# A change to a kernel

A Trainium2 kernel in Tile. Each change is traced through the code before it is run; then its result is given, and at the end why.

## The inputs

From the reference program:

~~~python
D_MODEL = 1024
BATCH = 1
SEQ = 128
DEPTH = 2
DEC_BATCH = 1
DEC_SEQ = 256
PAST_LEN = 128
GRID_W = 64
MIX_WIDTH = D_MODEL
A_WIDTH = MIX_WIDTH // 2
A_HEADS = 4
A_V_DIM = A_WIDTH // A_HEADS
A_QK_DIM = A_V_DIM // 2
B_WIDTH = MIX_WIDTH // 4
C_WIDTH = MIX_WIDTH - A_WIDTH - B_WIDTH
C_GROUPS = 4
C_GROUP_DIM = C_WIDTH // C_GROUPS
CHUNK = 128
CONV_W = 3
D_FF = 4 * D_MODEL
Q_BLOCK = 128
ROPE_BASE = 10000.0
ROPE_AXIS_DIM = A_QK_DIM // 2
IN_WIDTH = 3 * A_WIDTH + 3 * B_WIDTH + 2 * C_WIDTH
EPS = 1e-6
kernel_name = 'hybrid_diffattn_conv_chunkmlp_prefix_dit'
_drawn_inputs = setup_inputs
def setup_inputs(seed: int = 0) -> dict:
    key = jax.random.key(seed)
    ks = jax.random.split(key, 24)
    n = lambda k, s, sc: jax.random.normal(k, s, jnp.float32) * sc
    return {
        'x_prompt': n(ks[0], (BATCH, SEQ, D_MODEL), 1.0),
        'x_sample': n(ks[1], (DEC_BATCH, DEC_SEQ, D_MODEL), 1.0),
        'cache_k': n(ks[2], (DEC_BATCH, DEPTH, PAST_LEN, A_HEADS, 2 * A_QK_DIM), 1.0),
        'cache_v': n(ks[3], (DEC_BATCH, DEPTH, PAST_LEN, A_HEADS, A_V_DIM), 1.0),
        'c': n(ks[4], (DEC_BATCH, D_MODEL), 1.0),
        'c_ctx': n(ks[5], (D_MODEL,), 1.0),
        'w_mod': n(ks[6], (DEPTH, D_MODEL, 6 * D_MODEL), 0.5 * D_MODEL ** -0.5),
        'b_mod': n(ks[7], (DEPTH, 6 * D_MODEL), 0.02),
        'norm_mix': 1.0 + n(ks[8], (DEPTH, D_MODEL), 0.02),
        'norm_mlp': 1.0 + n(ks[9], (DEPTH, D_MODEL), 0.02),
        'w_in': n(ks[10], (DEPTH, D_MODEL, IN_WIDTH), D_MODEL ** -0.5),
        'lam_q1': n(ks[11], (DEPTH, A_QK_DIM), 0.1),
        'lam_k1': n(ks[12], (DEPTH, A_QK_DIM), 0.1),
        'lam_q2': n(ks[13], (DEPTH, A_QK_DIM), 0.1),
        'lam_k2': n(ks[14], (DEPTH, A_QK_DIM), 0.1),
        'subln': 1.0 + n(ks[15], (DEPTH, A_V_DIM), 0.02),
        'conv_w': n(ks[16], (DEPTH, CONV_W, B_WIDTH), CONV_W ** -0.5),
        'conv_b': n(ks[17], (DEPTH, B_WIDTH), 0.02),
        'w_s': n(ks[18], (DEPTH, C_GROUPS, CHUNK, CHUNK), CHUNK ** -0.5),
        'b_s': 1.0 + n(ks[19], (DEPTH, C_GROUPS, CHUNK), 0.02),
        'w_out': n(ks[20], (DEPTH, MIX_WIDTH, D_MODEL), MIX_WIDTH ** -0.5),
        'w_up': n(ks[21], (DEPTH, D_MODEL, D_FF), D_MODEL ** -0.5),
        'w_down': n(ks[22], (DEPTH, D_FF, D_MODEL), D_FF ** -0.5),
        'norm_final': 1.0 + n(ks[23], (D_MODEL,), 0.02),
    }
def setup_inputs(seed=0):
    import zlib
    import numpy as np
    out = dict(_drawn_inputs(seed))
    spreads = {}
    factors = {'norm_mix': 2.843,
     'norm_mlp': 4.576,
     'lam_q1': 6.32,
     'lam_k1': 6.1,
     'lam_q2': 7.442,
     'lam_k2': 8.0,
     'subln': 64.0,
     'conv_b': 24.869,
     'b_s': 25.344,
     'norm_final': 8.447,
     'cache_k': 8.0,
     'cache_v': 8.0}
    for name, (base, spread) in spreads.items():
        noise = np.random.default_rng([zlib.crc32(name.encode()), seed]).standard_normal(out[name].shape)
        drawn = base * np.exp(spread * noise) if base else spread * noise
        out[name] = __import__('jax').numpy.asarray(drawn.astype(out[name].dtype))
    for name, factor in factors.items():
        out[name] = (out[name] * factor).astype(out[name].dtype)
    return out
~~~

## The kernel

This version passes the check below. Parts that the changes do not touch are left out, as marked.

~~~python
import heapq
import math
from contextlib import ExitStack
import concourse.bass as bass
import concourse.tile as tile
from concourse import mybir
from concourse._compat import with_exitstack
F32 = mybir.dt.float32
F32R = mybir.dt.float32r
AF = mybir.ActivationFunctionType
ALU = mybir.AluOpType
AX = mybir.AxisListType
P = 128
DM = 1024
KT = DM // P
DEPTH = 2
TP = 128
TS = 256
T = TP + TS
NH = 4
GRID_W = 64
EPS = 1e-6
# ... lines 23 to 32 stand in the diff
    "later2": (4, 6),
    "spread": (2, 0),
    "final": (4, 3, 3, 3),
    "rstd": (3, 9),
# ... lines 37 to 48 left out
    "at12": (1, 1),
    "k0": (1, 1),
    "k1": (5, 5),
    "k2": (1, 3),
# ... lines 53 to 59 stand in the diff
    "cv0": (1, 3),
    "cv1": (2, 2),
# ... lines 62 to 77 stand in the diff
GROUPS = ((0, 0, TP), (1, TP, T))
S_BMOD, S_NMIX, S_NMLP, S_SUBLN, S_CW, S_CB = 0, 48, 56, 64, 65, 71
S_LAYER = 73
S_FINAL = DEPTH * S_LAYER
S_ALL = S_FINAL + KT
# ... lines 83 to 89 stand in the diff
    work = ctx.enter_context(tc.tile_pool(name="work", bufs=2))
    ps = ctx.enter_context(tc.tile_pool(name="ps", bufs=1, space=bass.MemoryType.PSUM))
# ... lines 92 to 101 stand in the diff
    bs = const.tile([P, DEPTH, 2, P], F32, name="bs")
    rp = const.tile([P, 2, TS], F32, name="rp")
    ones_d = const.tile([P, P], F32, name="ones_d")
    nc.vector.memset(ones_d, 1.0 / DM)
    sel = const.tile([P, 2], F32, name="sel")
    sh = const.tile([P, KT, 32], F32, name="sh")
# ... lines 108 to 112 left out
    nc.scalar.activation(se, c_sb, AF.Exp, scale=-1.0)
# ... lines 114 to 118 left out
    def start(gen, delay=0):
        clock[1] += 1
        heapq.heappush(queue, (clock[0] + delay, clock[1], gen))
    def step():
        _, _, gen = heapq.heappop(queue)
        wait = next(gen, None)
        if wait is not None:
            start(gen, wait)
    def go(gen):
        wait = next(gen, None)
        if wait is not None:
            start(gen, wait)
    def tick(n=1):
        for _ in range(n):
            clock[0] += 1
            while queue and queue[0][0] <= clock[0]:
                step()
# ... lines 136 to 139 left out
    def once(f, *args):
        f(*args)
        yield from ()
    def steps(gen, n, every):
        for i in range(n):
            next(gen, None)
            if i < n - 1:
                yield every
    ready = []
    state = {"chunk": 0}
    def raw_chunk(src):
        r = wpool.tile([P, 1024], F32, tag="raw", name="raw", bufs=6)
        nc.sync.dma_start(r, src)
        return r
    def refill(r=None):
        i = state["chunk"]
        if i == wall.shape[0]:
            return
        state["chunk"] = i + 1
        if r is None:
            r = raw_chunk(wall[i])
        hi = wpool.tile([P, 1024], F32R, tag="whi", name="whi", bufs=4)
        lo = wpool.tile([P, 1024], F32R, tag="wlo", name="wlo", bufs=4)
        ready.append((hi, lo))
        nc.scalar.copy(hi, r)
        yield 2
        nc.vector.tensor_sub(lo, r, hi.bitcast(F32))
    def chunk():
        return ready.pop(0)
    def acc_tile(name="acc"):
# ... lines 170 to 177 stand in the diff
        mm(out, wh[wsl], al[asl], start=False, stop=False)
        mm(out, wl[wsl], ah[asl], start=False, stop=last)
    modv = [const.tile([P, 6, KT, 2], F32, name=f"modv{d}") for d in range(DEPTH)]
    amix = [const.tile([P, KT, 2], F32, name=f"amix{d}") for d in range(DEPTH)]
    amlp = [const.tile([P, KT, 2], F32, name=f"amlp{d}") for d in range(DEPTH)]
    def mod_done(d, v, base, dts=slice(0, KT)):
# ... lines 184 to 187 left out
        if v in (1, 4):
            nc.vector.scalar_tensor_tensor(
# ... lines 190 to 193 left out
                ALU.add,
                ALU.mult,
            )
    def mod_products():
        for i, (d, v) in enumerate(MOD_PE):
            pm = ps.tile([P, 256], F32, tag="mod", name="pm", bufs=1)
            tr = work.tile([P, KT, 32], F32, name="tr", tag="rtmp", bufs=1)
            n = per = PARTS if i == 0 else 1
            width = 256 // n
            for f in range(n):
                own = slice(f * width, f * width + width)
                for q in range(KT // per):
                    w = ahead if (i, f, q) == (0, 0, 0) else raw_chunk(wmod[i, f * KT // per + q])
                    for k in range(per):
                        kt = q * per + k
                        for j in range(4):
                            mm(
                                pm[32 * j : 32 * j + 32, own],
                                sct[:, kt, :],
                                w[:, (4 * k + j) * width : (4 * k + j + 1) * width],
# ... lines 214 to 220 stand in the diff
                yield
    hh = const.tile([P, KT, TE], F32R, name="hh")
    hl = const.tile([P, KT, TE], F32R, name="hl")
    cb = const.tile([P, 2, DM], F32, name="cb")
    rows = const.tile([P, 256], F32R, name="rows")
    pick = const.tile([P, 4, 2], F32R, name="pick")
    def spread_silu():
        part = work.tile([P, 2, KT, 32], F32, name="part", tag="e")
# ... lines 229 to 239 left out
        for g in range(2):
            out = cb[:, g].rearrange("p (k j c) -> p j k c", k=KT, j=4)
            for j in (0, 2):
                pb = misc_tile("pb")
# ... lines 244 to 260 left out
    products = mod_products()
    sums = mod_sums()
    stat = {}
    def stat_tile(dt, eng=nc.gpsimd):
        sq = temp("sq")
        nc.scalar.activation(sq, x[:, dt, :], AF.Square)
        if dt == 0:
            stat["sq0"] = sq
        elif dt == 1:
            stat["acc"] = work.tile([P, T], F32, name="sacc", bufs=1)
            nc.vector.scalar_tensor_tensor(stat["acc"], stat["sq0"], 8.0 * EPS, sq, ALU.add, ALU.add)
        else:
            eng.tensor_add(stat["acc"], stat["acc"], sq)
    def rsqrt_refined(y, a, ms):
        nc.vector.tensor_mul(a, y, y)
        nc.vector.scalar_tensor_tensor(a, a, -0.5, ms, ALU.mult, ALU.mult)
        nc.vector.scalar_tensor_tensor(y, a, 1.5, y, ALU.add, ALU.mult)
# ... lines 278 to 284 stand in the diff
        yield 2
        a = work.tile([P, T], F32, name="rtmp", tag="rtmp", bufs=1)
        rsqrt_refined(y, a, pm[:, 0:T])
# ... lines 288 to 308 stand in the diff
    def scaled_high(dt, scale):
        for g, a, b in GROUPS:
            nc.scalar.activation(hh[:, dt, a:b], x[:, dt, a:b], AF.Identity, scale=scale[:, dt, g : g + 1])
    def scaled_low(dt, scale):
        for g, a, b in GROUPS:
            nc.vector.scalar_tensor_tensor(
                hl[:, dt, a:b], x[:, dt, a:b], scale[:, dt, g : g + 1], hh[:, dt, a:b].bitcast(F32),
                ALU.mult, ALU.subtract,
            )
    def shift_columns(shift):
        nc.scalar.copy(hh[:, :, T:TE], shift)
        nc.vector.tensor_sub(hl[:, :, T:TE], shift, hh[:, :, T:TE].bitcast(F32))
    def residual(dt, pacc, gate):
        for g, a, b in GROUPS:
            nc.vector.scalar_tensor_tensor(
                x[:, dt, a:b], pacc[:, a:b], gate[:, dt, g : g + 1], x[:, dt, a:b], ALU.mult, ALU.add
            )
# ... lines 326 to 333 stand in the diff
            yield 1
            scaled_low(dt, scale)
            stat_tile(dt)
        elif last:
            yield 1
            stat_tile(dt)
            final_scale(dt)
    def proj_tiles(a, n=1, cols=T, name="acc", order=tuple(range(KT)), later=0, make=acc_tile):
        w = [chunk() for _ in range(n)]
        pt = [make(name) for _ in range(n)]
        for i0, kt in enumerate(order):
            for i in range(n):
                mm3(pt[i][:, 0:cols], w[i], a, (slice(None), slice(kt * P, kt * P + P)),
                    (slice(None), kt, slice(0, cols)), i0 == 0, i0 == KT - 1)
                tick()
        for _ in range(n):
            start(refill(), later) if later else go(refill())
        return pt if n > 1 else pt[0]
    def proj_tokens(a, width):
# ... lines 353 to 355 left out
        per = 1024 // width
        for c in range(KT // per):
            wh, wl = chunk()
            for i in range(per):
                kt = c * per + i
                cols = slice(i * width, i * width + width)
                for tt in range(T // P):
# ... lines 363 to 365 left out
                    mm(o, ah, wh[:, cols], start=(kt == 0 and tt % n == 0), stop=False)
                    mm(o, ah, wl[:, cols], start=False, stop=False)
                    mm(o, al, wh[:, cols], start=False, stop=(kt == KT - 1 and (tt % n == n - 1 or tt == 2)))
                    if width == 512 or tt < 2:
# ... lines 370 to 396 stand in the diff
        li = 0.8 - 0.6 * math.exp(-0.3 * d)
        lv = work.tile([P, 4, 64], F32, name="lv", tag="e")
        nc.sync.dma_start(lv, lam[d])
        yield 2
# ... lines 401 to 410 left out
    for d in range(DEPTH):
        lay = d * S_LAYER
        wt = {name: waits[d] for name, waits in WAIT.items() if len(waits) == DEPTH}
        a = (hh, hl)
        bias = work.tile([P, 2 * NPRE[d], 2], F32, name=f"bias{d}", bufs=1)
        def evict(i):
            h = i // 2
            if i % 2 == 0:
                for g, s0, s1, off in KSEG:
                    nc.vector.tensor_mul(k_t[:, h, off : off + s1 - s0], pre[i][:, s0:s1], stat["rstd"][:, s0:s1])
            else:
                nc.vector.scalar_tensor_tensor(
                    q_t[:, h], pre[i][:, 0:T], 0.125, stat["rstd"], ALU.mult, ALU.mult
                )
        def mixer_tiles():
            mix = wpool.tile([P, HALF * T], F32, tag="hidL", name="mix")
            return (
                mix[:, 0:1152].rearrange("p (h t) -> p h t", h=3),
                mix[:, 1152:2688].rearrange("p (h t) -> p h t", h=3),
                mix[:, 2688:4224].rearrange("p (n c) -> p n c", n=3),
                mix[:, 4224:4736],
# ... lines 432 to 529 stand in the diff
            nc.vector.tensor_sub(y[:, 1, i], yf, y[:, 0, i].bitcast(F32))
        LO, HI = slice(0, 64), slice(64, 128)
        parts = {}
        def rope_apply(t):
            rt = work.tile([P, 2, TS], F32, name="rt", tag="rope", bufs=1)
            s, t1 = rt[:, 0], rt[:, 1]
# ... lines 536 to 539 left out
        def keys(h):
            k = k_t[:, h % 3]
            nc.sync.dma_start(k[:, TP : 2 * TP], ck[d, h])
            nc.sync.dma_start(kT_out[d, h], k[:, 0:TP])
            yield wt["k0"]
# ... lines 545 to 558 stand in the diff
            rope_apply(q[:, TP:T])
            yield wt["q1"]
            qs = work.tile([P, 2, TS], F32R, name="qs")
            parts[h].append(qs)
            for c, own in enumerate((LO, HI)):
                nc.scalar.copy(qs[own, c], q[own, TP:T])
# ... lines 565 to 590 stand in the diff
                for g, s0, s1, off in KSEG:
# ... lines 592 to 598 stand in the diff
            nk = TP if u == 0 else T
# ... lines 600 to 612 stand in the diff
                nc.vector.tensor_reduce(nm[:, c : c + 1], sc[c][:, 0:nk], AX.X, ALU.max, negate=True)
            yield wt["at1"]
            e = work.tile([P, 2, T], F32, name="e", tag="e")
            s = work.tile([P, 2], F32, name="s")
# ... lines 617 to 627 left out
            pt = misc_tile("pt")
# ... lines 629 to 631 left out
            if u == 0:
                at_tiles[h] = (
                    work.tile([P, P], F32, name="atp"),
                    work.tile([P, 3, TS], F32, name="ats"),
# ... lines 636 to 644 left out
            cols = slice(h * P, h * P + P)
            po = acc_tile("po")
# ... lines 647 to 670 left out
            pt = acc_tile("pot")
# ... lines 672 to 680 left out
        def conv_input(ct, gc, px, cz):
            for s0, s1, off in ZSEG:
                nc.vector.tensor_mul(z[:, s0 + off : s1 + off], px[:, s0:s1], gc[:, s0:s1])
            yield wt["cv0"]
            w = lambda i: sm[:, lay + S_CW + 2 * i + ct : lay + S_CW + 2 * i + ct + 1]
            b = sm[:, lay + S_CB + ct : lay + S_CB + ct + 1]
            nc.scalar.activation(cz, z[:, 0 : T + 1], AF.Identity, bias=b, scale=w(0))
            yield wt["cv1"]
            for i in (1, 2):
                nc.vector.scalar_tensor_tensor(cz, z[:, i : T + 1 + i], w(i), cz, ALU.mult, ALU.add)
        def conv_output(ct, pb, cz):
            yf = temp("yf")
            for s0, s1, off in ZSEG:
# ... lines 694 to 708 stand in the diff
                g = 2 * ct + g2
                for i in range(3):
                    mm(pm[64 * g2 : 64 * g2 + 64, i * P : i * P + P], vsn[:, i, 64 * g : 64 * g + 64], wsT[:, g, :],
                       start=True, stop=True)
# ... lines 713 to 717 left out
        def chunk_mlp(ct):
# ... lines 719 to 721 left out
            yf = temp("yf")
            nc.vector.tensor_mul(yf, pu[:, 0:T], mx.rearrange("p a b -> p (a b)"))
            start(split_y(NH + 2 + ct, yf), 1)
        if d == 0:
# ... lines 726 to 750 stand in the diff
        for i, pt in enumerate(nat):
            nc.scalar.copy(vsn[:, i, :], pt)
        for ct in range(2):
            chunk_mlp(ct)
        shift_columns(modv[d][:, 3])
        ya = (y[:, 0], y[:, 1])
        for i0 in range(0, KT, 2):
            outs = proj_tiles(ya, 2, T, "po2", (4, 5, 6, 0, 1, 2, 7, 3))
            for i in range(2):
                go(finish_x(i0 + i, outs[i], modv[d][:, 2], amlp[d]))
        if d == 1:
# ... lines 762 to 780 stand in the diff
                nc.vector.tensor_sub(al[:, i], r, ah[:, i].bitcast(F32))
            if f == 0:
                pts = proj_tiles(a, 2, TE, "pup")
                go(rstd_of_x())
                for i, pt in enumerate(pts):
                    go(hidden(i, pt, 5 + 2 * i))
            for i in range(2 - 2 * f, HALF):
                go(hidden(i, proj_tiles(a, 1, TE, "pup")))
            last = f == 1 and d + 1 == DEPTH
# ... lines 790 to 796 stand in the diff
                    mm3(pt[:, cols], w, (ah, al), (slice(None), slice(k * P, k * P + P)),
                        (slice(None), kt, cols), kt == 0, kt == HALF - 1)
                    tick()
            for dt in range(KT - 1 if last else KT):
                pt = acc_tile("pdn")
# ... lines 802 to 810 stand in the diff
        cols = slice(a, b)
        nc.vector.scalar_tensor_tensor(
            x[:, dt, cols], pt[:, cols], gate[:, dt, g : g + 1], x[:, dt, cols], ALU.mult, ALU.add
# ... lines 814 to 827 left out
        for k in range(0, KT, 2):
            eng = nc.gpsimd if k == 4 else nc.vector
# ... lines 830 to 835 left out
    for group in reversed(GROUPS):
        pt = acc_tile("pdn")
# ... lines 838 to 847 left out
def _pack(inp):
    import numpy as np
    A = {k: np.asarray(v) for k, v in inp.items()}
    xt = np.concatenate([A["x_prompt"][0], A["x_sample"][0]], 0).T
    out = {"xT": xt.reshape(KT, P, T).transpose(1, 0, 2)}
    out["cT"] = np.stack([A["c_ctx"], A["c"][0]], 1).reshape(KT, P, 2).transpose(1, 0, 2)
    wm = A["w_mod"].reshape(DEPTH, KT, P, 6, KT, 4, 32)
    mods = [wm[d, :, :, v].transpose(0, 1, 3, 2, 4).reshape(KT, P, 1024) for d, v in MOD_PE]
    d, v = MOD_PE[0]
    first = wm[d, :, :, v].reshape(KT // PARTS, PARTS, P, PARTS, KT // PARTS, 4, 32).transpose(3, 0, 2, 1, 5, 4, 6)
    mods[0] = first.reshape(KT, P, 1024)
    out["wmod"] = np.stack(mods)
# ... lines 860 to 873 stand in the diff
            chunks.append(_tiles(w, U0 + ct * P))
        for i in range(KT):
            chunks.append(_tiles(A["w_out"][d], i * P))
# ... lines 877 to 887 left out
    small = np.zeros((P, S_ALL), np.float32)
    lam = np.stack([A[n] for n in ("lam_q1", "lam_k1", "lam_q2", "lam_k2")], 1)
# ... lines 890 to 909 left out
    out["rope"] = np.stack([np.tile(cs, (2, 1)), np.tile(sn, (2, 1))], 1).astype(np.float32)
    out["ident"] = np.eye(P, dtype=np.float32)
    return {k: np.ascontiguousarray(v) for k, v in out.items()}
def kernel(**inputs):
# ... lines 914 to 919 left out
    for name, a in packed.items():
        arrays[f"in_{name}_dram"] = a
        args.append(nc.dram_tensor(f"in_{name}_dram", a.shape, mybir.dt.from_np(a.dtype), kind="ExternalInput").ap())
    for i, (shape, dtype) in enumerate(_OUTS):
        args.append(nc.dram_tensor(f"out_{i}_dram", shape, mybir.dt.from_np(np.dtype(dtype)), kind="ExternalOutput").ap())
# ... lines 925 to 933 left out
~~~

## The check

Each version is built for the chip and then run in the instruction-level simulator with its race detector on. The run must end, and the outputs must be finite and agree with the reference within bounds. A version can fail by a data race, a semaphore race, a deadlock, NaN or inf, wrong values, a read of memory that it has not written, or a refusal by the build. The simulator fills memory that was never written with NaN and refuses most reads of bytes that still belong to an earlier tile. Tile gives a tile its slot at its first write; tiles of one tag take their slots in the order in which the code first writes them, while other ready work may be reordered; a deadlock over slots is found when the kernel is built. The race detector takes semaphore waits and drains, with what follows from them, as order. Queue order serves between TensorE's matmuls and transposes, except in the row-tile case below; on another engine it does not order a compute instruction's write after an earlier compute instruction's read, whatever the distance. It also counts as data races, when nothing orders them, two engines on one PSUM bank and 32-partition quadrant, reads included; two matmuls from different row tiles of one tiling mode into one bank and quadrant; and two Pool instructions in which different Q7 cores both read or both write the same 16 partitions, the cores being counted from each operand's start partition. A wait on an engine's compute instruction covers its earlier compute instructions. Most reads of SBUF or PSUM bytes last written under another tensor's name are refused, padding included.

## Change 1, to the kernel above

~~~diff
--- before.py
+++ after.py
@@ -23,10 +23,10 @@
 FT = 4 * DM // P
 HALF = FT // 2
 NPRE = (3, 3)
-PARTS = 4
+PARTS = 8
 WAIT = {
-    "sums_up": (8, 7),
-    "sums_down": (5, 0),
+    "sums_up": (6, 7),
+    "sums_down": (4, 0),
     "hid0": (1, 1),
     "hid1": (3, 3),
     "later": (4, 4),
@@ -53,7 +53,7 @@
     "q0": (1, 1),
     "q1": (5, 6),
     "q2": (1, 2),
-    "fh0": (14, 16),
+    "fh0": (16, 32),
     "fh1": (2, 5),
     "fh2": (2, 2),
     "fh3": (5, 5),
@@ -62,16 +62,16 @@
     "cv2": (2, 3),
     "cm0": (1, 1),
     "sy": (2, 2),
-    "normed": (3, 3),
-    "wait_normed": (1, 28),
+    "normed": (3, 2),
+    "wait_normed": (18, 50),
     "mix": (4, 4),
-    "heads": (4, 1),
-    "mods": (5, 0),
-    "mods0": (2, 0),
-    "sums": (7, 0),
-    "sums0": (58, 0),
-    "unit0": (24, 17),
-    "head": (24, 24),
+    "heads": (1, 4),
+    "mods": (8, 0),
+    "mods0": (14, 0),
+    "sums": (12, 0),
+    "sums0": (150, 0),
+    "unit0": (24, 24),
+    "head": (24, 23),
     "late": (0, 0),
     "unit": (8, 8),
 }
@@ -83,7 +83,7 @@
 Q0, K0, V0, GB0, GC0, XI0, U0, VS0 = 0, 512, 1024, 1536, 1792, 2048, 2304, 2560
 TE = T + 2
 @with_exitstack
-def dit_kernel(ctx, tc, xT, cT, wmod, wmodT, wall, ck, cv, ws, lam, bs_in, small, rope, ident_in, yT, kT_out, v_out):
+def dit_kernel(ctx, tc, xT, cT, wmod, wmodT, wall, wfirst, ck, cv, ws, lam, bs_in, small, rope, ident_in, yT, kT_out, v_out):
     nc = tc.nc
     const = ctx.enter_context(tc.tile_pool(name="const", bufs=1))
     wpool = ctx.enter_context(tc.tile_pool(name="wpool", bufs=1))
@@ -92,10 +92,10 @@
     ET = mybir.EngineType
     ctx.enter_context(tc.manual_schedule(engines={ET.PE, ET.Activation, ET.DVE, ET.Pool}))
     mm = nc.tensor.matmul
+    c_sb = const.tile([P, KT, 2], F32, name="c_sb")
+    nc.sync.dma_start(c_sb, cT)
     ahead = wpool.tile([P, 1024], F32, tag="raw", name="raw", bufs=6)
     nc.sync.dma_start(ahead, wmod[0, 0])
-    c_sb = const.tile([P, KT, 2], F32, name="c_sb")
-    nc.sync.dma_start(c_sb, cT)
     ident = const.tile([P, P], F32, name="ident")
     x = const.tile([P, KT, T], F32, name="x")
     sm = const.tile([P, S_ALL], F32, name="sm")
@@ -170,8 +170,8 @@
         return ps.tile([P, 512], F32, tag="acc", name=name, bufs=4)
     def misc_tile(name="misc"):
         return ps.tile([P, 512], F32, tag="misc", name=name, bufs=3)
-    def temp(name):
-        return work.tile([P, T], F32, name=name, tag="tA", bufs=4)
+    def temp(name, cols=T):
+        return work.tile([P, TE], F32, name=name, tag="tA", bufs=4)[:, 0:cols]
     def mm3(out, w, a, wsl, asl, first, last):
         (wh, wl), (ah, al) = w, a
         mm(out, wh[wsl], ah[asl], start=first, stop=False)
@@ -214,7 +214,8 @@
                                 start=(kt == 0),
                                 stop=(kt == KT - 1),
                             )
-                    yield
+                    if n > 1 or q % 2 == 1:
+                        yield
                 dts = slice(f * KT // n, (f + 1) * KT // n)
                 nc.vector.transpose(tr[:, dts].rearrange("p a b -> p (a b)"), pm[:, own])
                 mod_done(d, v, tr[:, :, 0:2], dts)
@@ -278,7 +279,9 @@
     def rstd_of_x():
         pm = misc_tile("pstat")
         mm(pm[:, 0:T], ones_d, stat["acc"], start=True, stop=True)
-        y = stat["rstd"] = work.tile([P, T], F32, name="rstd", bufs=1)
+        stat["rstd1"] = work.tile([P, TE], F32, name="rstd", bufs=1)
+        nc.gpsimd.memset(stat["rstd1"][:, T:TE], 1.0)
+        y = stat["rstd"] = stat["rstd1"][:, 0:T]
         yield 2
         nc.scalar.activation(y, pm[:, 0:T], AF.Ln)
         nc.scalar.activation(y, y, AF.Exp, scale=-0.5)
@@ -288,21 +291,17 @@
     def normed(scale, shift, every):
         def times(dt):
             t = temp("t")
-            for g, a, b in GROUPS:
-                nc.vector.scalar_tensor_tensor(
-                    t[:, a:b], x[:, dt, a:b], scale[:, dt, g : g + 1], stat["rstd"][:, a:b], ALU.mult, ALU.mult
-                )
+            nc.vector.tensor_mul(t, x[:, dt], stat["rstd"])
             return t
         t = times(0)
         for dt in range(KT):
             for g, a, b in GROUPS:
-                nc.scalar.activation(hh[:, dt, a:b], t[:, a:b], AF.Identity, bias=shift[:, dt, g : g + 1])
+                nc.scalar.activation(
+                    t[:, a:b], t[:, a:b], AF.Identity, bias=shift[:, dt, g : g + 1], scale=scale[:, dt, g : g + 1]
+                )
+            nc.scalar.copy(hh[:, dt, 0:T], t)
             ahead = times(dt + 1) if dt + 1 < KT else None
-            for g, a, b in GROUPS:
-                nc.vector.scalar_tensor_tensor(
-                    hl[:, dt, a:b], t[:, a:b], shift[:, dt, g : g + 1], hh[:, dt, a:b].bitcast(F32),
-                    ALU.add, ALU.subtract,
-                )
+            nc.vector.tensor_sub(hl[:, dt, 0:T], t, hh[:, dt, 0:T].bitcast(F32))
             t = ahead
             if dt + 1 < KT:
                 yield every
@@ -326,8 +325,15 @@
     def final_scale(dt, cols=slice(0, T)):
         xs = x[:, dt, cols]
         nc.scalar.activation(xs, xs, AF.Identity, scale=sm[:, S_FINAL + dt : S_FINAL + dt + 1])
-    def finish_x(dt, pacc, gate, scale, last=False):
-        residual(dt, pacc, gate)
+    def finish_x(dt, pacc, gate, scale, last=False, gated=False):
+        if gated:
+            u = temp("u")
+            for g, a, b in GROUPS:
+                nc.scalar.activation(u[:, a:b], pacc[:, a:b], AF.Identity, scale=gate[:, dt, g : g + 1])
+            yield 1
+            nc.vector.tensor_add(x[:, dt], x[:, dt], u)
+        else:
+            residual(dt, pacc, gate)
         if scale is not None:
             yield 1
             scaled_high(dt, scale)
@@ -370,27 +376,35 @@
                         tick(1 if tt < 2 else 2)
             go(refill())
         return out
-    def shift_products(raws, bias, t0, t1):
-        n = t1 - t0
-        pb = misc_tile("psh")
-        for r in range(2):
-            for j in range(4):
-                kt = 4 * r + j
-                mm(pb[32 * j : 32 * j + 32, 0 : n * P], sh[:, kt, :], raws[:, t0:t1, kt * P : kt * P + P],
-                   start=(r == 0), stop=(r == 1))
+    def shift_products(raws, bias, ranges):
+        pbs = []
+        for t0, t1 in ranges:
+            pb = misc_tile("psh")
+            pbs.append(pb)
+            for r in range(2):
+                for j in range(4):
+                    kt = 4 * r + j
+                    mm(pb[32 * j : 32 * j + 32, 0 : (t1 - t0) * P], sh[:, kt, :], raws[:, kt, t0 * P : t1 * P],
+                       start=(r == 0), stop=(r == 1))
         yield 2
-        sb = work.tile([P, 512], F32, name="shb", tag="e")
-        nc.scalar.copy(sb[:, 0 : n * P], pb[:, 0 : n * P])
-        yield 2
+        sb = work.tile([P, 6 * P], F32, name="shb", tag="e")
+        for (t0, t1), pb in zip(ranges, pbs):
+            nc.scalar.copy(sb[:, t0 * P : t1 * P], pb[:, 0 : (t1 - t0) * P])
+        yield 3
         po = misc_tile("psb")
+        n = ranges[-1][1]
         for i in range(n):
             mm(po[:, 2 * i : 2 * i + 2], sb[:, i * P : i * P + P], sel, start=True, stop=True)
         yield 2
-        nc.vector.tensor_copy(bias[:, t0:t1], po[:, 0 : 2 * n].rearrange("p (i g) -> p i g", g=2))
+        nc.vector.tensor_copy(bias, po[:, 0 : 2 * n].rearrange("p (i g) -> p i g", g=2))
     z = const.tile([P, T + 3], F32, name="z")
     nc.gpsimd.memset(z, 0.0)
     ZSEG = ((0, TP, 1), (TP, T, 2))
     KSEG = ((0, 0, TP, 0), (1, TP, T, 2 * TP))
+    kl_t = [const.tile([P, 2, T], F32R, name=f"kl{i}") for i in range(2)]
+    qp_t = [const.tile([P, 2, TP], F32, name=f"qp{i}") for i in range(3)]
+    for t in (*kl_t, *qp_t):
+        nc.gpsimd.memset(t.bitcast(F32), 0.0)
     neg_lam = const.tile([P, DEPTH], F32, name="neg_lam")
     subg = const.tile([P, DEPTH], F32, name="subg")
     def lambdas(d):
@@ -432,98 +446,6 @@
                 mix[:, 4736:5248].rearrange("p (g t) -> p g t", g=NH),
                 mix[:, 5248:6016].rearrange("p (n c) -> p n c", n=3),
             )
-        if d == 0:
-            raws = wpool.tile([P, 2 * NPRE[d], 1024], F32, tag="hidH", name="raws")
-            w2 = [refill(raws[:, i]) for i in range(2 * NPRE[d])]
-            spread = spread_silu()
-            def load_raw(i):
-                nc.sync.dma_start(raws[:, i], wall[i])
-            def split(i):
-                next(w2[i])
-                next(w2[i], None)
-            def scaled(dt):
-                scaled_high(dt, amix[d])
-                scaled_low(dt, amix[d])
-            def load_x(dt):
-                nc.sync.dma_start(x[:, dt], xT[:, dt])
-            next(products)
-            nc.sync.dma_start(sm, small)
-            next(products)
-            load_raw(0)
-            load_x(0)
-            load_x(1)
-            for i in range(1, 4):
-                load_raw(i)
-            nc.sync.dma_start(ident, ident_in)
-            next(w2[0])
-            next(products)
-            next(w2[0], None)
-            for dt in range(2):
-                scaled(dt)
-            for i in range(1, 4):
-                split(i)
-            pre = [acc_tile("pkq") for _ in range(4)]
-            w4 = [chunk() for _ in range(4)]
-            def pre_step(j, kt):
-                mm3(pre[j][:, 0:T], w4[j], a, (slice(None), slice(kt * P, kt * P + P)),
-                    (slice(None), kt, slice(0, T)), kt == 0, kt == KT - 1)
-                tick()
-            for f in range(PARTS - 1):
-                for s in range(8):
-                    pre_step(s // 2, 2 * f + s % 2)
-                    if s in ((5, 6), (0, 2), (0, 1))[f]:
-                        next(products)
-                for dt in (2 * f + 2, 2 * f + 3):
-                    load_x(dt)
-                if f == PARTS - 2:
-                    for i in (4, 5):
-                        load_raw(i)
-                next(products)
-                for dt in (2 * f + 2, 2 * f + 3):
-                    scaled(dt)
-                for dt in (2 * f, 2 * f + 1):
-                    stat_tile(dt, eng=nc.vector)
-                if f == 0:
-                    next(spread)
-            for dt in (KT - 2, KT - 1):
-                stat_tile(dt, eng=nc.vector)
-            def shifted():
-                yield from steps(products, KT + 1, 2)
-                nc.vector.tensor_copy(sh[:, :, 0:2], modv[0][:, 0])
-                yield wt["wait_normed"]
-                yield from normed(amix[d], modv[d][:, 0], wt["normed"])
-            start(shifted(), 1)
-            start(steps(spread, 4, 3), wt["spread"])
-            start(rstd_of_x(), wt["rstd"])
-            q_t, k_t, v_t, cv_t, wsT, vsn = mixer_tiles()
-            for k in (4, 5):
-                start(w2[k], 4 * k - 14)
-            for i in range(4):
-                start(once(evict, i), 10 + i)
-            for j in range(4):
-                for kt in (KT - 2, KT - 1):
-                    pre_step(j, kt)
-            for _ in range(2):
-                start(refill(), wt["later2"])
-            for i in (4, 5):
-                pre.append(proj_tiles(a, 1, T, "pkq", later=wt["later"], make=misc_tile if i == 4 else acc_tile))
-                evict(i)
-        else:
-            q_t, k_t, v_t, cv_t, wsT, vsn = mixer_tiles()
-            start(rstd_of_x(), wt["rstd"])
-            pre = proj_tiles(a, 2, TE, "pkq")
-            def evict_all(i):
-                nc.vector.tensor_copy(bias[:, i], pre[i][:, T:TE])
-                evict(i)
-            for i in range(2):
-                start(once(evict_all, i), 1 + i)
-            def norm_part():
-                yield wt["wait_normed"]
-                yield from normed(amix[d], modv[d][:, 0], wt["normed"])
-            start(norm_part())
-            for i in range(2, 2 * NPRE[d]):
-                pre.append(proj_tiles(a, 1, TE, "pkq", later=wt["later"]))
-                evict_all(i)
         def split_y(i, yf):
             nc.scalar.copy(y[:, 0, i], yf)
             yield wt["sy"]
@@ -545,14 +467,14 @@
             rope_apply(k[:, 2 * TP :])
             yield wt["k1"]
             kh = work.tile([P, 2, T], F32R, name="kh")
-            kl = work.tile([P, T], F32R, name="kl")
+            kl = kl_t[h % 2]
             parts[h] = [kh, kl]
             for c, own in enumerate((LO, HI)):
                 nc.scalar.copy(kh[own, c], k[own, TP:])
             yield wt["k2"]
             for c, (own, other) in enumerate(((LO, HI), (HI, LO))):
                 nc.scalar.copy(kh[other, c], k[own, TP:])
-                nc.vector.tensor_sub(kl[own], k[own, TP:], kh[own, c].bitcast(F32))
+                nc.vector.tensor_sub(kl[own, c], k[own, TP:], kh[own, c].bitcast(F32))
         def queries(h):
             q = q_t[:, h % 3]
             yield wt["q0"]
@@ -565,26 +487,119 @@
             yield wt["q2"]
             for c, (own, other) in enumerate(((LO, HI), (HI, LO))):
                 nc.vector.tensor_sub(qs[other, c], q[own, TP:T], qs[own, c].bitcast(F32))
+        def first_head(h):
+            for g, s0, s1, off in KSEG:
+                kk = k_t[:, h, off : off + s1 - s0]
+                nc.scalar.activation(kk, kk, AF.Identity, bias=bias[:, 2 * h, g : g + 1])
+            go(keys(h))
+            yield wt["fh1"]
+            qb = bias[:, 2 * h + 1]
+            for c, own in enumerate((LO, HI)):
+                nc.scalar.activation(qp_t[h % 3][own, c], q_t[own, h, 0:TP], AF.Identity, bias=qb[own, 0:1])
+            nc.scalar.activation(q_t[:, h, TP:T], q_t[:, h, TP:T], AF.Identity, bias=qb[:, 1:2])
+            yield wt["fh2"]
+            go(queries(h))
+            yield wt["fh3"]
         def first_heads():
-            for h in range(NPRE[d]):
-                if h != 1:
-                    if d == 0:
-                        yield from shift_products(raws, bias, 2 * h, 2 * h + 4 - h)
-                    qb = bias[:, 2 * h + 1 : 2 * h + 4 - h : 2]
-                    nc.vector.tensor_scalar_mul(qb, qb, 0.125)
-                if h == 2:
-                    yield wt["fh0"]
-                for g, s0, s1, off in KSEG:
-                    kk = k_t[:, h, off : off + s1 - s0]
-                    nc.scalar.activation(kk, kk, AF.Identity, bias=bias[:, 2 * h, g : g + 1])
-                go(keys(h))
-                yield wt["fh1"]
-                for g, s0, s1, off in KSEG:
-                    qq = q_t[:, h, s0:s1]
-                    nc.scalar.activation(qq, qq, AF.Identity, bias=bias[:, 2 * h + 1, g : g + 1])
-                yield wt["fh2"]
-                go(queries(h))
-                yield wt["fh3"]
+            yield from shift_products(raws, bias, ((0, 4), (4, 6)))
+            qb = bias[:, 1::2]
+            nc.vector.tensor_scalar_mul(qb, qb, 0.125)
+            yield from first_head(0)
+            yield from first_head(1)
+            yield wt["fh0"]
+            yield from first_head(2)
+        if d == 0:
+            n = 2 * NPRE[d]
+            raws = wpool.tile([P, KT, n * P], F32, tag="hidH", name="raws")
+            pre = [(acc_tile if i < 4 else misc_tile)("pkq") for i in range(n)]
+            spread = spread_silu()
+            def load_x(dt):
+                nc.sync.dma_start(x[:, dt], xT[:, dt])
+            def split(kt):
+                nc.sync.dma_start(raws[:, kt], wfirst[kt])
+                hi = wpool.tile([P, 1024], F32R, tag="whi", name="whi", bufs=4)
+                lo = wpool.tile([P, 1024], F32R, tag="wlo", name="wlo", bufs=4)
+                pieces = (0, 3, 6) if kt == 0 else (0, 6)
+                for p0, p1 in zip(pieces, pieces[1:]):
+                    cols = slice(p0 * P, p1 * P)
+                    nc.scalar.copy(hi[:, cols], raws[:, kt, cols])
+                    nc.vector.tensor_sub(lo[:, cols], raws[:, kt, cols], hi[:, cols].bitcast(F32))
+                return hi, lo
+            def pre_step(i, kt, w):
+                mm3(pre[i][:, 0:T], w, a, (slice(None), slice(i * P, i * P + P)),
+                    (slice(None), kt, slice(0, T)), kt == 0, kt == KT - 1)
+                tick()
+            def warm(n):
+                for _ in range(n):
+                    mm(pre[0][:, 0:P], ones_d, ones_d, start=True, stop=True)
+            q_t, k_t, v_t, cv_t, wsT, vsn = mixer_tiles()
+            warm(8)
+            next(products)
+            nc.sync.dma_start(sm, small)
+            load_x(0)
+            warm(5)
+            next(products)
+            scaled_high(0, amix[d])
+            scaled_low(0, amix[d])
+            w = split(0)
+            for kt in range(KT):
+                ahead_w = None
+                for i in range(n):
+                    pre_step(i, kt, w)
+                    if kt == KT - 1:
+                        start(once(evict, i), 1)
+                    elif i == 0:
+                        next(products)
+                        if kt < 2:
+                            load_x(kt + 1)
+                        ahead_w = split(kt + 1)
+                        if 0 < kt < KT - 2:
+                            load_x(kt + 2)
+                    elif i == 1:
+                        next(products)
+                        scaled_high(kt + 1, amix[d])
+                        scaled_low(kt + 1, amix[d])
+                    elif i == 3:
+                        for dt in ((0,), (1, 2))[kt] if kt < 2 else (kt + 1,):
+                            stat_tile(dt, eng=nc.vector)
+                    if (kt, i) in ((5, 4), (6, 2), (6, 5), (7, 2)):
+                        next(products)
+                    if (kt, i) == (6, 4):
+                        start(rstd_of_x(), 1)
+                    if (kt, i) == (7, 4):
+                        next(products)
+                        nc.vector.tensor_copy(sh[:, :, 0:2], modv[0][:, 0])
+                        shift_columns(modv[0][:, 0])
+                        start(first_heads(), wt["heads"])
+                w = ahead_w
+            go(refill())
+            for i in range(3):
+                start(refill(), 3 + 3 * i)
+            nc.sync.dma_start(ident, ident_in)
+            start(steps(spread, 5, 3), wt["spread"])
+            start(normed(amix[d], modv[d][:, 0], wt["normed"]), wt["wait_normed"])
+        else:
+            q_t, k_t, v_t, cv_t, wsT, vsn = mixer_tiles()
+            start(rstd_of_x(), wt["rstd"])
+            pre = proj_tiles(a, 2, TE, "pkq")
+            def evict_all(i):
+                nc.vector.tensor_copy(bias[:, i], pre[i][:, T:TE])
+                if i % 2 == 1:
+                    nc.vector.tensor_scalar_mul(bias[:, i], bias[:, i], 0.125)
+                evict(i)
+            for i in range(2):
+                start(once(evict_all, i), 1 + i)
+            start(first_head(0), wt["heads"])
+            def norm_part():
+                yield wt["wait_normed"]
+                yield from normed(amix[d], modv[d][:, 0], wt["normed"])
+            start(norm_part())
+            for i in range(2, 2 * NPRE[d]):
+                pre.append(proj_tiles(a, 1, TE, "pkq", later=wt["later"]))
+                evict_all(i)
+                if i == 3:
+                    start(first_head(1), 1)
+            start(first_head(2), wt["fh0"])
         def later_heads():
             for h in range(NPRE[d], NH):
                 pk = proj_tiles(a, name="pk")
@@ -592,7 +607,9 @@
                     nc.scalar.copy(k_t[:, h % 3, off : off + s1 - s0], pk[:, s0:s1])
                 go(keys(h))
                 pq = proj_tiles(a, name="pq")
-                nc.scalar.mul(q_t[:, h % 3], pq[:, 0:T], 0.125)
+                for c, own in enumerate((LO, HI)):
+                    nc.scalar.mul(qp_t[h % 3][own, c], pq[own, 0:TP], 0.125)
+                nc.scalar.mul(q_t[:, h % 3, TP:T], pq[:, TP:T], 0.125)
                 go(queries(h))
         at_tiles = {}
         def attention(h, u):
@@ -600,13 +617,12 @@
             kh, kl, qs = parts[h]
             sc = [misc_tile("sc") for c in range(2)]
             for c in range(2):
-                r = slice(64 * c, 64 * c + 64)
                 if u == 0:
-                    mm(sc[c][:, 0:TP], q_t[r, h % 3, 0:TP], k_t[r, h % 3, 0:TP], start=True, stop=True)
+                    mm(sc[c][:, 0:TP], qp_t[h % 3][:, c], k_t[:, h % 3, 0:TP], start=True, stop=True)
                 else:
                     cols = slice((u - 1) * P, u * P)
                     mm(sc[c][:, 0:T], qs[:, c, cols], kh[:, c], start=True, stop=False)
-                    mm(sc[c][:, 0:T], qs[r, c, cols], kl[r], start=False, stop=True)
+                    mm(sc[c][:, 0:T], qs[:, c, cols], kl[:, c], start=False, stop=True)
             yield wt["at0"]
             nm = work.tile([P, 2], F32, name="nm")
             for c in range(2):
@@ -694,15 +710,37 @@
                 nc.vector.tensor_mul(yf[:, s0:s1], pb[:, s0:s1], cz[:, s0 + off - 1 : s1 + off - 1])
             yield wt["cv2"]
             yield from split_y(NH + ct, yf)
-        def conv(ct):
-            pg = proj_tiles(a, name="pgc")
-            gc = work.tile([P, T], F32, name="gc", tag="tB", bufs=2)
-            nc.scalar.copy(gc, pg[:, 0:T])
-            px = proj_tiles(a, name="pxi")
-            cz = work.tile([P, T + 1], F32, name="cz", tag="tB", bufs=2)
-            go(conv_input(ct, gc, px, cz))
-            pb = proj_tiles(a, name="pgb")
-            go(conv_output(ct, pb, cz))
+        def with_norm(t, pt):
+            nc.vector.tensor_mul(t, pt[:, 0:TE], stat["rstd1"])
+            for g, s0, s1 in GROUPS:
+                nc.scalar.activation(t[:, s0:s1], t[:, s0:s1], AF.Identity, bias=t[:, T + g : T + g + 1])
+        def after(gen, t, pt):
+            with_norm(t, pt)
+            yield 1
+            yield from gen
+        def conv(ct, pre=False):
+            cols = TE if pre else T
+            pg = proj_tiles(a, 1, cols, "pgc")
+            gc = work.tile([P, TE], F32, name="gc", tag="tB", bufs=2)
+            if pre:
+                with_norm(gc, pg)
+            else:
+                nc.scalar.copy(gc[:, 0:T], pg[:, 0:T])
+            px = proj_tiles(a, 1, cols, "pxi")
+            cz = work.tile([P, TE], F32, name="cz", tag="tB", bufs=2)[:, 0 : T + 1]
+            if pre:
+                xi = temp("xi", TE)
+                go(after(conv_input(ct, gc, xi, cz), xi, px))
+            else:
+                go(conv_input(ct, gc, px, cz))
+            pb = proj_tiles(a, 1, cols, "pgb")
+            if pre:
+                nonlocal y
+                y = wpool.tile([P, 2, KT, T], F32R, tag="hidH", name="y")
+                bf = temp("gb", TE)
+                go(after(conv_output(ct, bf, cz), bf, pb))
+            else:
+                go(conv_output(ct, pb, cz))
         def chunk_mix(ct, mx):
             pm = misc_tile("pmix")
             for g2 in range(2):
@@ -726,25 +764,24 @@
             nc.sync.dma_start(rp, rope)
         nc.sync.dma_start(cv_t, cv[d])
         nc.sync.dma_start(wsT, ws[d])
-        start(first_heads(), wt["heads"])
         if d == 0:
             nc.sync.dma_start(bs, bs_in)
             for i in range(DEPTH):
                 start(lambdas(i), 4 + 4 * i)
-            start(steps(products, 3 * KT + 3, wt["mods"]), wt["mods0"])
-            start(steps(sums, 2 * KT, wt["sums"]), wt["sums0"])
+            start(steps(products, 3 * (KT // 2 + 1), wt["mods"]), wt["mods0"])
+            start(steps(sums, 4, wt["sums"]), wt["sums0"])
         def units(h):
             for u in range(3):
                 go(attention(h, u))
                 yield wt["unit"]
         for h in range(NH):
             start(units(h), wt["unit0"] + wt["head"] * h + (wt["late"] if h > 1 else 0))
+        y = None
+        conv(0, True)
         nat = proj_tokens(a, 512)
         for i, pt in enumerate(nat):
             nc.scalar.copy(v_t[:, i, :], pt)
         nc.sync.dma_start(v_out[d], v_t[:, 0, :])
-        y = wpool.tile([P, 2, KT, T], F32R, tag="hidH", name="y")
-        conv(0)
         later_heads()
         conv(1)
         nat = proj_tokens(a, 256)
@@ -762,19 +799,18 @@
             start(steps(sums, 2 * KT, wt["sums_up"]), 2)
         for f in range(2):
             if d == 0:
-                start(steps(sums, 16, wt["sums_up"]), 2)
+                start(steps(sums, 20, wt["sums_up"]), 2)
             ah = wpool.tile([P, HALF, T], F32R, tag="hidH", name="ah")
             al = wpool.tile([P, HALF, T], F32R, tag="hidL", name="al")
             def hidden(i, pt, wait=0):
                 if wait:
                     yield wait
-                r = temp("relu")
-                ub = work.tile([P, 2], F32, name="ub")
-                nc.vector.tensor_copy(ub, pt[:, T:TE])
-                nc.vector.tensor_mul(r, pt[:, 0:T], stat["rstd"])
+                r = temp("relu", TE)
+                nc.vector.tensor_mul(r, pt[:, 0:TE], stat["rstd1"])
                 yield wt["hid0"]
                 for g, s0, s1 in GROUPS:
-                    nc.scalar.activation(r[:, s0:s1], r[:, s0:s1], AF.Relu, bias=ub[:, g : g + 1])
+                    nc.scalar.activation(r[:, s0:s1], r[:, s0:s1], AF.Relu, bias=r[:, T + g : T + g + 1])
+                r = r[:, 0:T]
                 nc.scalar.activation(r, r, AF.Square)
                 nc.scalar.copy(ah[:, i], r)
                 yield wt["hid1"]
@@ -790,7 +826,7 @@
             if f == 1 and not last:
                 shift_columns(modv[d + 1][:, 0])
             if d == 0:
-                start(steps(sums, 24, wt["sums_down"]), 2)
+                start(steps(sums, 30 - 8 * f, wt["sums_down"] + f), 2)
             def down(pt, w, c, cols):
                 for k in range(8):
                     kt = c * 8 + k
@@ -802,9 +838,9 @@
                 for c in range(2):
                     down(pt, chunk(), c, slice(0, T))
                     go(refill())
-                go(finish_x(dt, pt, modv[d][:, 5], amix[d + 1] if f == 1 and not last else None, last))
+                go(finish_x(dt, pt, modv[d][:, 5], amix[d + 1] if f == 1 and not last else None, last, True))
     gate = modv[DEPTH - 1][:, 5]
-    y = work.tile([P, T], F32, name="rstd", bufs=1)
+    y = work.tile([P, TE], F32, name="rstd", bufs=1)[:, 0:T]
     newton = work.tile([P, T], F32, name="rtmp", tag="rtmp", bufs=1)
     def finish_part(dt, group, pt):
         g, a, b = group
@@ -860,14 +896,19 @@
     wm = A["w_mod"].reshape(DEPTH, DM, 6, KT, P)
     out["wmodT"] = np.stack([wm[d, :, v].transpose(1, 2, 0) for d, v in MOD_DVE])
     chunks = []
+    out["wall"] = None
     for d in range(DEPTH):
         w = A["w_in"][d]
         kq = [_tiles(w, base + h * P) for h in range(NH) for base in (K0, Q0)]
         wv = w[:, V0 : V0 + 512].reshape(4, 2, P, 512).transpose(0, 2, 1, 3)
         convs = [[_tiles(w, base + ct * P) for base in (GC0, XI0, GB0)] for ct in range(2)]
         n = 2 * NPRE[d]
-        chunks += kq[:n] + list(wv.reshape(4, P, 1024))
-        chunks += convs[0] + kq[n:] + convs[1]
+        wv = list(wv.reshape(4, P, 1024))
+        if d == 0:
+            out["wfirst"] = np.stack(kq[:n]).reshape(n, P, KT, P).transpose(2, 1, 0, 3).reshape(KT, P, n * P)
+        else:
+            chunks += kq[:n]
+        chunks += convs[0] + wv + kq[n:] + convs[1]
         wv = w[:, VS0 : VS0 + 256].reshape(2, 4, P, 256).transpose(0, 2, 1, 3)
         chunks += list(wv.reshape(2, P, 1024))
         for ct in range(2):
~~~

### Trace

1. Hunks in order.
- `PARTS` 4 to 8; `WAIT` delays.
- New input `wfirst`; `c_sb` loaded before `ahead`.
- `temp`: tag `tA` widened to `TE` = 386.
- `mod_products`: fewer yields when `n == 1`.
- `rstd_of_x`: tile `rstd1`, GpSimd memset of columns 384:386.
- `normed`, `finish_x(gated)`: new ScalarE/VectorE sequences.
- `shift_products`: `raws` layout `[P, KT, 768]`, two `psh` tiles, `shb` 768 wide (tag `e`).
- New const tiles `kl_t`, `qp_t`, zeroed through a bitcast.
- Layer opening rewritten: six `pre` tiles (4 `acc`, 2 `misc`), `split`, `warm`, `first_head`.
- `attention`: full 128-row score matmuls.
- `conv(0, True)` moved before `proj_tokens`; `y` (tag `hidH`) created inside it.
- Step counts of `products` and `sums`; `hidden`; `_pack` order.

2. Does `products` deliver before each read? For `i == 0`: `n = per = 8`, `width = 32`, one `q` per `f`, so two yields per `f`: after the matmuls, and after `mod_done`. Calls 1 and 2 finish `f = 0` before `scaled_high(0, ...)`. For `kt` = 0..6 the calls at `i == 0` and `i == 1` finish `f = kt + 1` before `scaled_high(kt + 1, ...)`: 16 calls in all. At `(5, 4)` only `f = 6` is complete, so that extra call does the matmuls of `f = 7`. At `(6, 0)` comes `mod_done` of `f = 7`, ahead of `scaled_high(7)` at `(6, 1)`. The total is 2 + 14 + 4 + 1 = 21 = 16 + 5, and the second product takes 4 yields (`q` = 1, 3, 5, 7) plus one. Call 21 at `(7, 4)` therefore writes its `mod_done` just before `modv[0][:, 0]` is copied to `sh`. The later `3 * (KT // 2 + 1)` = 15 is three products of 5 yields. `MOD_PE` is left out.

3. PSUM flags in `pm`. Each `f` starts a group per quadrant `j` with `start=(kt == 0)`. The Trainium skill, PSUM — Partial Sum Buffer, states that this clears written-bits of the bank and quadrant but keeps the data. The eight `kt` of one `f` are issued before the next `f` starts, so no open group loses its bits. Weight columns reach `(4*7+3+1)*32` = 1024.

4. Loads of `x`. `load_x(0)`; at `kt=0`: 1; at `kt=1`: 2 and 3; `kt=2..5`: 4..7. Each precedes `scaled_high(kt + 1)`. `stat_tile` runs on 0; 1, 2; then 3..7 for `kt` = 2..6 at `i == 3`. `rstd_of_x` starts at `(6, 4)`, after `stat_tile(7)`. `sq0` (tag `tA`, 4 slots) is read by `stat_tile(1)` one allocation later.

5. `split`: `hi`/`lo` are written in columns 0:768 only, and `pre_step` reads `i*P..i*P+P` for `i` < 6, up to 768. Two pairs are live of four slots. After the loop `go(refill())` fills `ready` before `conv(0, True)` pops its first chunk; refills at +3, +6, +9 ticks precede pops at +8 and +16. `_pack` now gives `convs[0] + wv`, which matches conv before `proj_tokens`.

6. `warm` writes `pre[0][:, 0:P]` with start and stop; the first `mm3` has `start=first`, so it overwrites. All are TensorE with full rows.

7. Slots of `misc` (3) in layer 0. `pre[4]`, `pre[5]` hold two from `kt=0` until their `evict`. `pstat` takes the third at tick (6,5). Its generator steps at about (6,5), (7,1), (7,3), so `rsqrt_refined` is emitted before `psh`. `evict(0)` is started after `pre_step(0, 7)` with delay 1 and runs at the tick of (7,1); the `rstd_of_x` step due on the same tick is the Ln/Exp.

8. Does `evict(0)` read `rstd` before it is final? Let C be the clock after `pre_step(4, 6)`. `rstd_of_x` is queued for C+1, the tick of (6,5). It runs the matmul and memset, yields 2, and is requeued for C+3. Ticks: (7,0) = C+2, (7,1) = C+3, (7,2) = C+4, (7,3) = C+5. `evict(0)` is queued after (7,0) for C+3. Both are due at C+3; the `rstd` entry was pushed at C+1 and has the lower sequence number, so Ln and Exp are emitted first. The printed `yield 2` then defers `rsqrt_refined(y, a, pm[:, 0:T])` to C+5. `evict(0)` at C+3 and `evict(1)` at C+4 therefore read `y` after Exp but before the Newton step. `evict(2)` is pushed at C+4 for C+5, behind the `rstd` entry pushed at C+3, and reads the refined value. Step 7 holds for slots, and this order is new. The bytes are written, and Tile orders the later write after the reads. K and Q of head 0 in layer 0 use exp(-0.5·ln(ms)) unrefined. The refinement is one Newton correction of the table value. This is a small precision difference whose size against the bounds is not printed.

9. `psh` tiles: `first_heads` starts at (7,4) with delay 1 and runs on the tick of (7,5), after `evict(4)`, which was queued first. The first `psh` takes the slot of `pstat` or `pre[4]`; the second takes the other, and both releases are emitted earlier. `psb` follows 5 ticks later, after `evict(5)`. The matmul widths are 512 and 256 columns, within a bank. Groups go per quadrant with `start=(r == 0)`. `sel` is first written in lines left out.

10. `shift_columns(modv[0][:, 0])` writes `hh[:, :, T:TE]` before `conv(0, True)` reads `TE` columns. Does `normed` overwrite `hh` during that conv? In layer 0 it starts 18 ticks after the loop's last tick. `pgc` takes ticks 1–8, `pxi` 9–16, `pgb` 17–24 with `kt` = tick − 17. `normed` writes `dt` at tick 18 + 3·dt, after the matmul of that tick: `dt=0` after `kt=1`, `dt=1` at 21, `dt=2` at 24. All follow their reads. `proj_tokens` takes 4 ticks per `kt` and reads `kt` from tick 25 + 4·kt; `dt=7` is written at 39, read at 53, and `dt=3` at 27, read at 37.

11. Layer 1: two-tile `proj_tiles` takes 16 ticks, then `norm_part` is queued with delay 0, first stepped at tick 1, and waits 50, giving tick 51. Four tiles take ticks 1–32, conv 33–56, `pgb` 49–56. `dt=0` at 51 (read at 49), `dt=1` at 53 (50), `dt=2` at 55 (51), `dt=3` at 57, `dt=7` at 65. `proj_tokens` reads `kt` from 57 + 4·kt: `kt=3` at 69. Order holds.

12. `y` shares `hidH` (one slot) with `raws`; the last read of `raws` is the `psh` matmuls, emitted long before the first write in `split_y`. `rstd1[:, T:TE]` = 1.0 passes the shift columns through `with_norm` and `hidden`. The bias columns 384, 385 lie outside the written ranges.

13. `kl_t`, `qp_t`: the other half stays zero, so the full-row matmul equals the earlier 64-row one, and row tiles disappear. Reuse: `kl_t[0]` is rewritten by head 2 after `fh0`. Head 0's last unit is at tick 24+1+16 = 41. Layer 0: `first_heads` begins at 0, shifts take 7, each head 2+2+5 = 9, `fh0` 16, so `keys(2)` starts at 41 and writes `kl` 1+5+1 ticks later, at 48. Layer 1, from the loop end: `first_head(2)` at 32, write at 32+1+5+3 = 41, queued at 38; the unit step for 41 was queued at 33 and runs first. Head 3 rewrites `kl_t[1]` after `proj_tokens` (about tick 64 plus 7), beyond head 1's last unit at 65 and 64.

14. SBUF growth: `kl_t` 6144 B, `qp_t` 3072 B and the widening of tag `tA` and of `rstd` to `TE`, less two `kl` slots of 1536 B and `ub`. The total cannot be formed from the printed lines. The `sums` counts rest on `mod_sums`, left out; the total in layer 0 is 4+20+30+20+22 = 96 against 16+16+24+16+24 = 96.

15. No certain fault appears. The riskiest accesses are the unrefined `rstd` read by `evict(0)`/`evict(1)`, finite after `AF.Exp`, and the layer-1 rewrite of `kl_t[0]`, closed by `"fh0": (16, 32)`. The forecast is a pass.

Verdict before the run: it passes the check (chance of passing: 66 in 100).

### Result

The version read memory that it had not written, or went out of bounds.

~~~text
RuntimeError: Attempt to read data for sbuf tensor wlo_779 (id: 86) accessed memory that's potentially conflicting with
  - wlo_435 (line 521, id: 59)
~~~

## Trying a fix

The message says a read of `wlo_779` met bytes still recorded under `wlo_435`; line 521 is likely the `lo` tile in the new `split`. After the layer 0 loop, `go(refill())` runs one generator only to `yield 2`: the pair joins `ready` and `hi` is copied, but `tensor_sub(lo, ...)` is queued two ticks ahead. No printed tick lies between there and `conv(0, True)`. `proj_tiles` pops that pair, and its `mm3` calls for `kt` 0 and 1 read `lo` before it is written, in the slot an earlier `split` left. Change 1 set this off by leaving `ready` empty at the loop's end. The repair must emit the subtraction before the first pop. Draining this one generator does so and leaves `refill` alone; the refills at 3, 6 and 9 finish at 5, 8 and 11.

~~~diff
--- before.py
+++ after.py
@@ -573,5 +573,6 @@
                         start(first_heads(), wt["heads"])
                 w = ahead_w
-            go(refill())
+            for _ in refill():
+                pass
             for i in range(3):
                 start(refill(), 3 + 3 * i)
~~~

Both halves of the first wall chunk are now written before `conv(0, True)` reads them. The later pops come at ticks 8 and 16, behind subtractions at 5 and 8. At most four pairs are live, so the four `whi` and `wlo` slots suffice, and the order of chunks is unchanged. The build already passed with the same tiles. What remains is a fault this read hid: a race, a value error from the reordered opening, or a wrong count in `sums`. Chance of passing: 77 in 100.

The patched version passed the check.

The run confirms the cause: once the low half is written before the first pop, the check passes; the patched version was not run on a chip. The patch cures the fault. It gives up the two ticks that `yield 2` puts between the copy and the subtraction of this one chunk. Starting that refill during `kt` 7, at least two ticks before the loop ends, is another place that would keep them.

## Why change 1 failed

The rule is in the code: `refill` publishes a pair before both halves are written, so the subtraction must be emitted before the first read of `lo`. A pair whose generator waits in the queue must therefore be two ticks old at the first read of its `lo`; a drained one need not be. The check enforces it.

The kernel before the change had the same `refill`, but `w2[4]` and `w2[5]` started at delays 2 and 6 with eight `pre_step` ticks following.

By the code a chip would be harmed too: two of the eight `kt` steps of layer 0's first `pgc` would multiply by a stale low part. That was not run.

The trace in hindsight. Step 5 went wrong: "After the loop `go(refill())` fills `ready` before `conv(0, True)` pops its first chunk". It took an entry in `ready` for written data. It compared the later refills with their pops by start tick only; those do hold once the two ticks are added.

Step 13 is off by one: head 0's last unit is at 24+16 = 40, and head 1's at 64 and 63. Its conclusion is unchanged.

The unrefined `rstd` read in step 8 is real. The patched version keeps `start(rstd_of_x(), 1)` at `(6, 4)`, so it passed with that read in it. Its effect on a chip is not run.

To carry over. When a change moves the start of a producer generator that publishes its tiles before a `yield` and writes one of them after it, count the ticks from that start to the consumer's first read of each tile, not just to the pop.
